# A change to a kernel

A Trainium2 kernel in Tile for eight cores. Each change is traced through the code before it is run; then its result is given, and at the end why.

## The inputs

From the reference program:

~~~python
D_MODEL = 1024
BATCH = 1
SEQ = 1024
DEPTH = 4
CTX_LEN = 256
GRID_W = 64
N_MIXERS = 3
WIDTH = D_MODEL
POOL_WINDOWS = (2, 4, 8, 16)
N_POOL_GROUPS = 4
POOL_GROUP = WIDTH // N_POOL_GROUPS
HEAD_DIM = 64
N_HEADS = WIDTH // HEAD_DIM
WIN_ROWS_MAX = 8
WIN_COLS = 16
CONV_WIDTH = 3
EPS = 1e-6
N_POOL_LAYERS = (DEPTH + 2) // 3
N_NA_LAYERS = (DEPTH + 1) // 3
N_CONV_LAYERS = DEPTH // 3
kernel_name = "hybrid_pool_natten_shortconv_dit"
_drawn_inputs = setup_float32
def setup_float32(seed: int = 0) -> dict:
    key = jax.random.key(0)
    ks = jax.random.split(key, 20)
    nrm = jax.random.normal
    d, w = D_MODEL, WIDTH
    return {
        "x": nrm(ks[0], (BATCH, SEQ, d), jnp.float32),
        "c": nrm(ks[1], (BATCH, d), jnp.float32),
        "ctx": nrm(ks[2], (BATCH, CTX_LEN, d), jnp.float32),
        "c_ctx": nrm(ks[3], (d,), jnp.float32),
        "norm_g": 1.0 + 0.02 * nrm(ks[4], (DEPTH, d), jnp.float32),
        "ada_w": 0.5 * d ** -0.5 * nrm(ks[5], (DEPTH, d, 3 * d), jnp.float32),
        "ada_b": 0.01 * nrm(ks[6], (DEPTH, 3 * d), jnp.float32),
        "pool_w_in": d ** -0.5 * nrm(ks[7], (N_POOL_LAYERS, d, 2 * w), jnp.float32),
        "pool_w_grp": POOL_GROUP ** -0.5 * nrm(ks[8], (N_POOL_LAYERS, N_POOL_GROUPS, POOL_GROUP, POOL_GROUP), jnp.float32),
        "pool_scale": 1.0 + 0.1 * nrm(ks[9], (N_POOL_LAYERS, w), jnp.float32),
        "pool_w_out": w ** -0.5 * nrm(ks[10], (N_POOL_LAYERS, w, d), jnp.float32),
        "na_w_in": d ** -0.5 * nrm(ks[11], (N_NA_LAYERS, d, 4 * w), jnp.float32),
        "na_rpb": 0.1 * nrm(ks[12], (N_NA_LAYERS, N_HEADS, 2 * WIN_ROWS_MAX - 1, 2 * WIN_COLS - 1), jnp.float32),
        "na_w_out": w ** -0.5 * nrm(ks[13], (N_NA_LAYERS, w, d), jnp.float32),
        "conv_w_in": d ** -0.5 * nrm(ks[14], (N_CONV_LAYERS, d, 4 * w), jnp.float32),
        "conv_dw": CONV_WIDTH ** -0.5 * nrm(ks[15], (N_CONV_LAYERS, CONV_WIDTH, w), jnp.float32),
        "conv_db": 0.01 * nrm(ks[16], (N_CONV_LAYERS, w), jnp.float32),
        "conv_w_out": w ** -0.5 * nrm(ks[17], (N_CONV_LAYERS, w, d), jnp.float32),
        "final_g": 1.0 + 0.02 * nrm(ks[18], (d,), jnp.float32),
    }
def setup_float32(seed=0):
    import zlib
    import numpy as np
    out = dict(_drawn_inputs(seed))
    spreads = {}
    factors = {'ctx': 2.981,
     'norm_g': 4.291,
     'ada_b': 3.778,
     'na_rpb': 8.0,
     'conv_db': 64.0,
     'final_g': 8.147}
    for name, (base, spread) in spreads.items():
        noise = np.random.default_rng([zlib.crc32(name.encode()), seed]).standard_normal(out[name].shape)
        drawn = base * np.exp(spread * noise) if base else spread * noise
        out[name] = __import__('jax').numpy.asarray(drawn.astype(out[name].dtype))
    for name, factor in factors.items():
        out[name] = (out[name] * factor).astype(out[name].dtype)
    return out
def setup_inputs():
    return {k: jnp.asarray(v).astype(jnp.bfloat16) for k, v in setup_float32(0).items()}
~~~

## The kernel

This version passes the check below. Parts that the changes do not touch are left out, as marked.

~~~python
import numpy as np
import ml_dtypes
import concourse.bass as bass
from concourse import mybir
from concourse.kernels.custom_comms.operand import get_peer_info
from concourse.libnrt import PhysicalAddress
BF = mybir.dt.bfloat16
H = mybir.dt.float16
F32 = mybir.dt.float32
ALU = mybir.AluOpType
ACTF = mybir.ActivationFunctionType
AX = mybir.AxisListType
GROUP = [list(range(8))]
EPS = 1e-6
WINDOWS = (2, 4, 8, 16)
NEG = -30000.0
def input_shard_spec():
    eight = ("core_a", "core_b", "hbm")
    return {
        "ada_w": (None, None, eight),
        "ada_b": (None, eight),
        "na_rpb": (None, eight, None, None),
    }
def _pool_tables(length, n):
# ... lines 25 to 27 left out
    for r in range(8):
        t0 = r * n
        for g, w in enumerate(WINDOWS):
            for o in range(n):
                t = t0 + o
                lo, hi = max(t - w // 2, 0), min(t + w // 2, length)
                for s in range(lo, hi):
                    v = 1.0 / (hi - lo)
# ... lines 36 to 43 left out
def _mask_tables():
    col = np.full((128, 4, 32), NEG, np.float32)
    row = np.full((128, 12), NEG, np.float32)
    starts = (0, 8, 24, 32)
    for p in range(128):
        ri, c = (p % 64) // 16, p % 16
        for cb in range(4):
            q = cb * 16 + c
            lo = min(max(q - 8, 0), 48) - starts[cb]
            col[p, cb, lo:lo + 16] = 0.0
        row[p, ri:ri + 8] = 0.0
    return col, row
def _side_start(r):
    return 32 * r - 8 * ((r + 7) // 8) - 8 * (r // 7)
def _perm():
    m = np.zeros((128, 128), np.float32)
    for p in range(128):
        h, ri, c = p // 64, (p % 64) // 16, p % 16
        m[h * 64 + (3 - ri) * 16 + (15 - c), p] = 1.0
    return m
def _bf(a):
    return np.ascontiguousarray(a).astype(ml_dtypes.bfloat16)
def _h(a):
    return np.ascontiguousarray(a).astype(np.float16)
def _logical_cores(node):
    found = [PhysicalAddress.from_phys(i, node_id=node) for i in range(128)]
    return {pa.to_logical(): pa for pa in found}
def kernel(tc, ins, outs):
# ... lines 72 to 103 left out
    with (
        tc.tile_pool(name="const", bufs=1) as cp,
        tc.tile_pool(name="wts", bufs=1) as wp,
        tc.tile_pool(name="acts", bufs=1) as ap_,
        tc.tile_pool(name="small", bufs=2) as sp,
        tc.tile_pool(name="dscr", bufs=1, space=bass.MemoryType.DRAM) as dp,
        tc.psum_pool(name="ps", bufs=2) as pp,
        tc.manual_schedule(engines={mybir.EngineType.PE, mybir.EngineType.Activation, mybir.EngineType.SP, mybir.EngineType.DVE, mybir.EngineType.Pool}),
    ):
        xin, cin = ins["x"][0], ins["ctx"][0]
        recent = []
        def wdma(dst, src, after=None):
            d = nc.sync.dma_start(out=dst, in_=src)
            sync = mybir.DependencyInfo(mybir.DependencyClass.Sync, mybir.DependencyReason.DATA)
            if len(recent) >= 5:
                tc.add_manual_dep(d.ins, recent[-5], sync, reason="bounded queue")
            if after is not None:
                tc.add_manual_dep(d.ins, after, sync, reason="behind the exchange")
            recent.append(d.ins.name)
        def load_ada(l, between=None, after=None):
            t = wp.tile([128, 8, 384], BF, name="ada", bufs=2)
            v = ins["ada_w"][l].rearrange("(k p) n -> p k n", p=128)
            for k in range(0, 8, 4):
                wdma(t[:, k:k + 4, :], v[:, k:k + 4, :], after)
                after = None
                if between is not None and k == 0:
                    between()
            return t
        ones = cp.tile([128, 128], H, name="ones")
        dve.memset(ones[:], 1.0)
        wz = ap_.tile([128, 512], BF, name="wz", tag="gs")
        dve.memset(wz[:], 0.0)
        hc0 = ap_.tile([128, 1024], BF, name="hc0", tag="hc")
        dve.memset(hc0[:], 0.0)
        ident = cp.tile([128, 128], H, name="ident")
        c_in = sp.tile([16, 128], BF, name="c_in", tag="p", bufs=6)
        ctan = sp.tile([128, 16], F32, name="ctan")
# ... lines 141 to 144 left out
        prm_a = sp.tile([44, 128], BF, name="prm_a", tag="p", bufs=6)
# ... lines 146 to 148 left out
        tabt = cp.tile([128, 864], H, name="tabt")
        nc.gpsimd.dma_start(out=tabt[:], in_=tab_d[bass.ds(p_pid * 128, 128), :])
        at_ = {}
        def own_index():
            p = nc.sync.partition_id()
            at_.update(own=p, next=(p + 1) % 8, prev=(p + 7) % 8, side=p * 32 - ((p + 7) // 8 + p // 7) * 8)
        ada0 = load_ada(0, own_index)
        sp_pid, s_next, s_prev = at_["own"], at_["next"], at_["prev"]
        xb = ap_.tile([128, 1024], BF, name="xb")
# ... lines 158 to 161 left out
        mhalf = cp.tile([128, 1], F32, name="mhalf")
        pool.memset(mhalf[:], -0.5)
        def load_half(src, src0, after=None, free=0):
            t = wp.tile([128, 8, 1024], BF, name="w16", bufs=4)
            v = src.rearrange("(k p) n -> p k n", p=128)
            for s in range(0, 1024, 512):
                for k in range(0, 8, 2):
                    wdma(t[:, k:k + 2, s:s + 512], v[:, k:k + 2, src0 + s:src0 + s + 512], after if free == 0 else None)
                    free -= 1
            return t
        def load_wout(src, after=None):
            t = wp.tile([128, 8, 1024], BF, name="wout", bufs=2)
            v = src.rearrange("(k p) n -> p k n", p=128)
            for k in range(8):
                wdma(t[:, k:k + 1, :], v[:, k:k + 1, :], after)
                after = None
            return t
        def load_grp(j):
            t = wp.tile([128, 4, 2, 256], BF, name="wgrp", bufs=1)
            for g in range(0, 4, 2):
                wdma(t[:, g:g + 2].rearrange("p g k n -> p (g k) n"), ins["pool_w_grp"][j, g:g + 2].rearrange("g (k p) n -> p (g k) n", p=128))
            return t
        w0u = load_half(ins["pool_w_in"][0], 0)
        w0g = load_half(ins["pool_w_in"][0], 1024)
        prm_b = sp.tile([48, 128], BF, name="prm_b", tag="p", bufs=6)
        cb_ = ap_.tile([32, 1024], BF, name="cb_")
        rdram = dp.tile([2, 512], BF, name="rdram")
        mflat = ap_.tile([128, 392], BF, name="mflat", tag="recvk")
        restt = ap_.tile([128, 268], H, name="restt", tag="tG")
# ... lines 191 to 206 left out
        def warm(n, src):
            ps = pp.tile([128, 512], F32, name="warm", tag="s2")
            for _ in range(n):
                pe.matmul(ps[:, 0:src.shape[1]], ones[:], src[:], start=True, stop=True)
        def condition():
            warm(6, wz)
            c_ps = pp.tile([128, 512], F32, name="mm")
            pe.matmul(c_ps[:, 0:16], c_in[:], ident[0:16, 0:16], start=True, stop=True)
            cpr = sp.tile([128, 16], F32, name="cpr")
            dve.tensor_copy(cpr[:], c_ps[:, 0:16])
            act.activation(ctan[:], cpr[:], ACTF.Tanh, scale=0.5)
            csl = sp.tile([128, 16], F32, name="csl")
            dve.scalar_tensor_tensor(csl[:], ctan[:], 1.0, cpr[:], op0=ALU.add, op1=ALU.mult)
            dve.tensor_scalar(cst[:].rearrange("p k w -> p w k"), csl[:].rearrange("p (w k) -> p w k", w=2), 0.5, None, op0=ALU.mult)
            warm(2, wz)
        cst = cp.tile([128, 8, 2], H, name="cst")
        prm = cp.tile([128, 92], F32, name="prm")
        hprm = cp.tile([128, 48], F32, name="hprm")
        def params(src, p0, p1):
            ps = pp.tile([128, 512], F32, name="pt")
            pe.matmul(ps[:, 0:p1 - p0], src[:], ident[0:p1 - p0, 0:p1 - p0], start=True, stop=True)
            dve.tensor_copy(prm[:, p0:p1], ps[:, 0:p1 - p0])
        def mod_part(l, wt, send, i, before_add=None):
            ps = pp.tile([128, 512], F32, name="pt")
            for t in range(3):
                for k in range(8):
                    pe.matmul(ps[:, 2 * t:2 * t + 2], wt[:, k, t * 128:(t + 1) * 128], cst[:, k, :], start=k == 0, stop=k == 7)
            if before_add is not None:
                before_add()
            dve.tensor_tensor(
                send[:, i * 6:(i + 1) * 6].rearrange("p (t w) -> p t w", w=2),
                ps[:, 0:6].rearrange("p (t w) -> p t w", w=2),
                prm[:, 32 + 3 * l:35 + 3 * l].unsqueeze(2).broadcast_to([128, 3, 2]),
                op=ALU.add,
            )
        def mod_share(layers, send):
            m = len(layers) * 6
            allm = sp.tile([128, 8, 18], F32, name="mall", tag=f"mall{layers[0]}", bufs=1)
            with tc.collective(replica_groups=GROUP, shared_outs=[allm[:, :, 0:m]], sems=1) as cc:
                inc = cc.remote_dma_broadcast_einops(allm[:, :, 0:m], send[:, 0:m], remote_sem=cc.sems[0], repeat="R p f -> S p R f")
                cc.wait_inc(cc.sems[0], inc, acquire=[allm[:, :, 0:m]])
            def take():
                out_ = {}
                for i, l in enumerate(layers):
                    md = cp.tile([128, 24, 2], F32, name=f"md{l}")
                    dve.tensor_copy(md[:].rearrange("p (R t) w -> p R (t w)", t=3), allm[:, :, i * 6:(i + 1) * 6])
                    out_[l] = {}
                    for w in range(2 if l < 2 else 1):
                        a = cp.tile([128, 8], F32, name=f"a{l}{w}")
                        dve.scalar_tensor_tensor(a[:], md[:, 8:16, w], 1.0, prm[:, 8 * l:8 * l + 8], op0=ALU.add, op1=ALU.mult)
                        out_[l][w] = (a, md[:, 0:8, w], md[:, 16:24, w])
                return out_
            return take
        def gate_eye(gcol):
            dg = sp.tile([128, 8, 128], H, name="dg", bufs=1)
            pool.tensor_tensor(dg[:], ident[:].unsqueeze(1).broadcast_to([128, 8, 128]), gcol.unsqueeze(2).broadcast_to([128, 8, 128]), op=ALU.mult)
            return dg
        def gate_row(l, w, gcol, dg=None):
            rows = 128 if w == 0 else 32
            dg = dg or gate_eye(gcol)
            gt = ap_.tile([rows, 1024], H, name=f"gate{l}{w}", tag=f"gate{l if w == 0 else 2}", bufs=1)
            gp = pp.tile([128, 1024], F32, name="s2")
            for hh in range(2):
                pe.matmul(gp[0:rows, hh * 512:(hh + 1) * 512], ones[:, 0:rows], dg[:, hh * 4:(hh + 1) * 4, :].rearrange("p a b -> p (a b)"), start=True, stop=True)
            act.copy(gt[:], gp[0:rows, :])
            return gt
        SEGS = ((0, 512), (512, 768), (768, 1024))
        def rms(src, rows, name, segs=((0, 1024),), aside=None):
            junk = sp.tile([128, 1024], BF, name="junk", bufs=1)
            ss = sp.tile([rows, 3], F32, name="ss" + name)
            r = sp.tile([rows, 1], F32, name="rs" + name)
            for i, (c0, c1) in enumerate(segs):
                act.activation(junk[0:rows, c0:c1], src[:, c0:c1], ACTF.Square, accum_out=ss[:, i:i + 1])
                if aside is not None:
                    aside(c0, c1)
            if len(segs) == 1:
                dve.tensor_scalar(ss[:, 0:1], ss[:, 0:1], 1024 * EPS, None, op0=ALU.add)
            else:
                dve.scalar_tensor_tensor(ss[:, 1:2], ss[:, 0:1], 1024 * EPS, ss[:, 1:2], op0=ALU.add, op1=ALU.add)
                dve.tensor_tensor(ss[:, 0:1], ss[:, 1:2], ss[:, 2:3], op=ALU.add)
            pool.tensor_tensor(r[:], ss[:, 0:1], mhalf[0:rows, :], op=ALU.pow)
            return r
        def exchange_edges(x, eb):
            sends = [(x[0:8, :], eb[0:8]), (x[120:128, :], eb[32:40])]
            with tc.collective(replica_groups=GROUP, shared_outs=[v for _, v in sends], sems=len(sends)) as cc:
                for (src, v), sm in zip(sends, cc.sems):
                    inc = cc.remote_dma_broadcast_einops(v, src, remote_sem=sm, repeat="R p f -> S p R f")
                    cc.wait_inc(sm, inc, acquire=[v])
        def take_edges(hc, eb):
            for off, slot in ((0, v_next), (32, v_prev)):
                dve.tensor_copy(hc[off:off + 8, :], eb[off:off + 8, bass.ds(slot, 1), :].rearrange("p a f -> p (a f)"))
        def ends(v, n):
            return bass.AP(v.tensor, v.offset, [list(v.ap[0]), [n, 4], [n - 8, 2], [1, 8]])
        def pool_layer(j, x, c, hc, mods, wu, wgt, wg, wo, eb=None, after_u=None, within_g=None, fold=None, fold_late=None):
            nt = 160 if c is not None else 128
            tx = ap_.tile([128, 640], H, name="tx", tag="tx")
            hw = 224 if c is not None else 64
            th_ = ap_.tile([128, hw], H, name="thx", tag="sendq" if c is not None else "thx")
            if c is not None:
                first_mods()
                take0 = mod_share([0], send0)
            rx = rms(x, 128, "x", ((0, 1024),) if c is not None else SEGS)
            if c is None:
# ... lines 310 to 312 left out
            if c is not None:
                rh = rms(hc, 128, "h")
                mods.update(take0()[0])
                (ac, bc, _) = mods[1]
                dve.tensor_scalar(th_[:], tabt[:, 640:640 + hw], rh[:], None, op0=ALU.mult)
                small_loads()
            (ax, bx, _) = mods[0]
            hD = ap_.tile([128, 8, 4, nt], H, name="hD", tag="big1")
            hI = ap_.tile([128, 8, nt], H, name="hI", tag="tA")
            mixed_in = ap_.tile([128, 8, nt], H, name="uD", tag="tB")
            gs = ap_.tile([128, 8, nt], H, name="gs")
            at = ap_.tile([128, 8, nt], H if j == 0 else BF, name="at")
            if c is None:
                xr = ap_.tile([128, 1024], H, name="xr", tag="xb")
# ... lines 327 to 330 left out
            def stage_i():
                for k in range(8):
                    ks = slice(k * 128, (k + 1) * 128)
                    t = pp.tile([128, 512], F32, name="ti", tag="pt" if k % 2 else "mm")
                    pe.matmul(t[:, 0:128], x[:, ks], tx[:, 512:640], start=True, stop=True, skip_group_check=True)
                    if k % 2 or c is not None:
                        dve.tensor_scalar(hI[:, k, 0:128], t[:, 0:128], ax[:, k:k + 1], bx[:, k:k + 1], op0=ALU.mult, op1=ALU.add)
                    else:
                        act.activation(hI[:, k, 0:128], t[:, 0:128], ACTF.Identity, bias=bx[:, k:k + 1], scale=ax[:, k:k + 1])
            def stage_d():
                for k in range(8):
                    ks = slice(k * 128, (k + 1) * 128)
                    t = pp.tile([128, 512], F32, name="td", tag="s2" if k % 2 else "pt" if c is None else "mm")
                    xd = t[:, 0:512].rearrange("p (g t) -> p g t", g=4)
                    pe.matmul(t[:, 0:512], x[:, ks], tx[:, 0:512], start=True, stop=False, skip_group_check=True)
                    if c is not None:
                        ti = pp.tile([128, 512], F32, name="ti", tag="pt")
# ... lines 348 to 356 left out
            def side_d(k):
                ks = slice(k * 128, (k + 1) * 128)
                tq = pp.tile([128, 512], F32, name="pt")
                pe.matmul(tq[:, 0:160], hc[:, ks], th_[:, 64:224], start=True, stop=True, skip_group_check=True)
                cd = tq[:, 0:128].rearrange("p (g t) -> p g t", g=4)
                dve.tensor_scalar(hD[:, k, :, 128:160], cd, ac[:, k:k + 1], None, op0=ALU.mult)
                dve.tensor_scalar(hI[:, k, 128:160], tq[:, 128:160], ac[:, k:k + 1], bc[:, k:k + 1], op0=ALU.mult, op1=ALU.add)
            def stage_u():
                for g in range(4):
                    ps = pp.tile([128, 512], F32, name="mm")
                    for e in range(2):
                        n = 2 * g + e
                        for k in range(8):
                            pe.matmul(ps[:, e * 128:(e + 1) * 128], wu[:, k, n * 128:(n + 1) * 128], hD[:, k, g, 0:128], start=k == 0, stop=k == 7)
                        if c is not None:
                            side_d(n)
                    act.copy(mixed_in[:, 2 * g:2 * g + 2, 0:128], ps[:, 0:256].rearrange("p (a t) -> p a t", a=2))
            def side_u():
                ps = pp.tile([128, 512], F32, name="mm")
                for n in range(8):
                    for k in range(8):
                        pe.matmul(ps[:, n * 32:(n + 1) * 32], wu[:, k, n * 128:(n + 1) * 128], hD[:, k, n // 2, 128:160], start=k == 0, stop=k == 7)
                act.copy(mixed_in[:, :, 128:160], ps[:, 0:256].rearrange("p (a t) -> p a t", a=8))
            def stage_g(within, groups=range(4), between=None):
                for g in groups:
                    within(g)
                    ps = pp.tile([128, 512], F32, name="mm")
# ... lines 384 to 389 left out
                    th = sp.tile([128, 2 * nt], F32, name="th")
                    act.activation(th[:], ps[:, 0:2 * nt], ACTF.Tanh, scale=0.5)
                    dve.scalar_tensor_tensor(gs[:, 2 * g:2 * g + 2, :].rearrange("p a t -> p (a t)"), th[:], 1.0, ps[:, 0:2 * nt], op0=ALU.add, op1=ALU.mult)
            def mix(g):
                ps2 = pp.tile([128, 512], F32, name="ym", tag="mm" if g % 2 else "pt")
                for e in range(2):
                    for cc_ in range(2):
                        pe.matmul(ps2[:, e * nt:(e + 1) * nt], wg[:, g, cc_, e * 128:(e + 1) * 128], mixed_in[:, 2 * g + cc_, :], start=cc_ == 0, stop=cc_ == 1)
                for e in range(2):
                    n = 2 * g + e
                    dve.scalar_tensor_tensor(at[:, n, :], ps2[:, e * nt:(e + 1) * nt], hprm[:, 8 * j + n:8 * j + n + 1], gs[:, n, :], op0=ALU.mult, op1=ALU.mult)
            def mix_out(wo, keep=None):
                y = [pp.tile([128, 512], F32, name="y", tag=tag) for tag in ("s2", "s2", "pt")]
                def part(ns, q):
                    (a, b) = SEGS[q]
                    for n in ns:
                        pe.matmul(y[q][:, 0:b - a], at[:, n, 0:128], wo[:, n, a:b], start=n == 0 and keep is None, stop=n == 7)
# ... lines 407 to 411 left out
                for q in range(3):
                    part(range(2), q)
                mix(3)
                for q in range(3):
                    part(range(2, 8), q)
                return y
            if c is None:
# ... lines 419 to 430 left out
        def out_proj(at, wo, late=False):
            parts = [pp.tile([128, 512], F32, name="y", tag=tag) for tag in ("s2", "mm", "pt")]
            every_n = range(8)
            order = [(0, range(6)), (1, range(6)), (2, range(2)), (0, (6, 7)), (1, (6, 7)), (2, range(2, 8))] if late else [(q, every_n) for q in range(3)]
            for q, ns in order:
                (a, b) = SEGS[q]
                for n in ns:
                    pe.matmul(parts[q][:, 0:b - a], at[:, n, 0:128], wo[:, n, a:b], start=n == 0, stop=n == 7)
            return parts
        def side_out(at, wo):
            y = pp.tile([128, 1024], F32, name="s2")
            for n in range(8):
                for k in range(8):
                    pe.matmul(y[:, n * 32:(n + 1) * 32], wo[:, k, n * 128:(n + 1) * 128], at[:, k, 128:160], start=k == 0, stop=k == 7)
            return y[:, 0:256].rearrange("p (k t) -> p k t", k=8)
        def residual(y, gate, src, rows, folded=()):
            xn_ = ap_.tile([rows, 1024], H, name=f"res{rows}", tag="resx" if rows == 128 else "tV", bufs=2 if rows == 128 else 1)
            for (a, b), ps in zip(SEGS, y):
                if (a, b) in folded:
                    dve.tensor_tensor(xn_[:, a:b], ps[0:rows, 0:b - a], src[:, a:b], op=ALU.add)
                    continue
                tmp = sp.tile([128, 512], H, name="rtmp")
                dve.tensor_tensor(tmp[0:rows, 0:b - a], ps[0:rows, 0:b - a], gate[:, a:b], op=ALU.mult)
                dve.tensor_tensor(xn_[:, a:b], tmp[0:rows, 0:b - a], src[:, a:b], op=ALU.add)
            return xn_
        def fold_gate(eng, wo, gate, ks, a, b):
            for k in ks:
                eng.tensor_tensor(wo[:, k, a:b], wo[:, k, a:b], gate[:, a:b], op=ALU.mult)
        mods0 = {}
        send0 = sp.tile([128, 18], F32, name="msend", bufs=2)
        def first_mods():
            condition()
            mod_part(0, ada0, send0, 0, lambda: params(prm_a, 0, 44))
            warm(5, wz)
            warm(1, xb[:, 0:512])
        sendm = sp.tile([128, 18], F32, name="msend", bufs=2)
        rmaskt = cp.tile([128, 12], H, name="rmaskt")
        joff = (8, 0, 0, -8)
        Tall = ap_.tile([128, 4, 28, 32], BF, name="Tall")
# ... lines 470 to 472 left out
        def after_u():
            params(prm_b, 44, 92)
            dve.tensor_scalar(hprm[:], prm[:, 44:92], 0.5, None, op0=ALU.mult)
            ps = pp.tile([128, 512], F32, name="pt")
            for k in range(8):
                pe.matmul(ps[:, k * 32:(k + 1) * 32], cb_[:, k * 128:(k + 1) * 128], ident[0:32, 0:32], start=True, stop=True)
            side["cT"] = ap_.tile([128, 8, 32], H, name="cT", tag="gate2")
            act.copy(side["cT"][:].rearrange("p k t -> p (k t)"), ps[:, 0:256])
        def bias_table():
            mps = pp.tile([128, 512], F32, name="pt")
            pe.matmul(mps[:, 0:392], restt[:, 0:128], mflat[:], start=True, stop=True)
            mtab = ap_.tile([128, 392], F32, name="mtab", tag="recvv")
# ... lines 485 to 487 left out
            for cb in range(4):
                def mview(i0, n):
                    o = 8 + joff[cb] + i0 * 31
                    m = mtab[:]
                    return bass.AP(m.tensor, m.offset + o, [list(m.ap[0]), [31, n], [1, 32]])
                cm = cmaskt[:, cb, :].unsqueeze(1).broadcast_to([128, 12, 32])
                pool.tensor_tensor(T1[:, cb], mview(0, 12), cm, op=ALU.add)
# ... lines 495 to 497 left out
        def within_g(g):
            if g == 1:
                gates0[0] = gate_row(0, 0, mods0[0][2])
            if g == 2:
                mod_part(1, ada1, sendm, 0)
                later.append(mod_share([1], sendm))
                bias_table()
        at, y = pool_layer(0, xb, cb_, hc0, mods0, w0u, w0g, g0, wo0, None, after_u, within_g)
        wq = load_half(ins["na_w_in"][0], 0)
        wk = load_half(ins["na_w_in"][0], 1024)
        wv = load_half(ins["na_w_in"][0], 2048)
        wg = load_half(ins["na_w_in"][0], 3072)
        x1 = residual(y, gates0[0], xb, 128)
        mods = {}
        def scaled_eye(r, rows, name):
            t = ap_.tile([rows, rows], H, name="se" + name, tag="tx" if rows == 128 else "thx")
            dve.tensor_scalar(t[:], tabt[0:rows, 512:512 + rows], r[:], None, op0=ALU.mult)
            return t
        hT = ap_.tile([128, 8, 160], H, name="hT")
        ex = scaled_eye(rms(x1, 128, "x", SEGS), 128, "x")
        yc = side_out(at, wo0)
        warm(6, x1[:, 0:512])
        mods.update(later[0]())
        def hidden(w, src, e, c0, n):
            (a, b, _) = mods[1][w]
            for k in range(8):
                ks = slice(k * 128, (k + 1) * 128)
                ps = pp.tile([128, 512], F32, name="pt" if k % 2 else "mm")
                pe.matmul(ps[:, 0:n], src[:, ks], e[:], start=True, stop=True)
                if k % 2:
                    dve.tensor_scalar(hT[:, k, c0:c0 + n], ps[:, 0:n], a[:, k:k + 1], b[:, k:k + 1], op0=ALU.mult, op1=ALU.add)
                else:
                    act.activation(hT[:, k, c0:c0 + n], ps[:, 0:n], ACTF.Identity, bias=b[:, k:k + 1], scale=a[:, k:k + 1])
        hidden(0, x1, ex, 0, 128)
        c1 = ap_.tile([128, 8, 32], H, name="c1", tag="tV")
        spread = lambda v: v.unsqueeze(2).broadcast_to([128, 8, 32])
        ctmp = sp.tile([128, 512], H, name="rtmp")
        ctv = ctmp[:, 0:256].rearrange("p (k t) -> p k t", k=8)
        dve.tensor_tensor(ctv, yc, spread(mods0[1][2]), op=ALU.mult)
        dve.tensor_tensor(c1[:], ctv, side["cT"][:], op=ALU.add)
        csq = sp.tile([128, 1024], BF, name="junk", bufs=1)
        act.activation(csq[:, 0:256], c1[:].rearrange("p k t -> p (k t)"), ACTF.Square)
        def proj(wt, nt, scale, send, hooks={}, late={}):
            for n in range(0, 8, 2):
                hooks.get(n, lambda: None)()
                ps = pp.tile([128, 512], F32, name="mm")
                for e in range(2):
                    for k in range(8):
                        pe.matmul(ps[:, e * nt:(e + 1) * nt], wt[:, k, (n + e) * 128:(n + e + 1) * 128], hT[:, k, 0:nt], start=k == 0, stop=k == 7)
                dst = send[:, n:n + 2, :].rearrange("p a t -> p (a t)")
                if (n // 2) % 2:
                    act.mul(dst, ps[:, 0:2 * nt], scale)
                else:
                    dve.tensor_scalar(dst, ps[:, 0:2 * nt], scale, None, op0=ALU.mult)
                late.get(n, lambda: None)()
        def to_heads(send, recv, cc, sem):
            inc = cc.remote_dma_broadcast_einops(recv[:], send[:], remote_sem=sem, rearrange="R p S f -> S p R f")
            cc.wait_inc(sem, inc, acquire=[recv[:]])
        cr = sp.tile([32, 2], F32, name="cr", bufs=1)
        crd = sp.tile([32, 32], H, name="crd", bufs=1)
        crow = {}
        def ctx_scale():
            ps = pp.tile([128, 512], F32, name="pt")
            for k in range(8):
                pe.matmul(ps[0:32, 0:1], csq[:, k * 32:(k + 1) * 32], ones[:, 0:1], start=k == 0, stop=k == 7)
            dve.tensor_scalar(cr[:, 0:1], ps[0:32, 0:1], 1024 * EPS, None, op0=ALU.add)
            pool.tensor_tensor(cr[:, 1:2], cr[:, 0:1], mhalf[0:32, :], op=ALU.pow)
            dve.tensor_scalar(crd[:], tabt[0:32, 512:544], cr[:, 1:2], None, op0=ALU.mult)
        def ctx_spread():
            crow[0] = pp.tile([128, 512], F32, name="pt")
            pe.matmul(crow[0][:, 0:32], ones[0:32, :], crd[:], start=True, stop=True)
        def hidden_ctx():
            (a, b, _) = mods[1][1]
            hc1 = hT[:, :, 128:160]
            dve.tensor_tensor(hc1, c1[:], crow[0][:, 0:32].unsqueeze(1).broadcast_to([128, 8, 32]), op=ALU.mult)
            dve.tensor_tensor(hc1, hc1, spread(a[:]), op=ALU.mult)
            dve.tensor_tensor(hc1, hc1, spread(b), op=ALU.add)
        QB = ap_.tile([128, 16, 128], H, name="QB", tag="big1")
        pool.memset(QB[:], 0.0)
        vT = ap_.tile([128, 8, 160], H, name="recvv")
        kT = ap_.tile([128, 8, 160], H, name="recvk")
        qT = ap_.tile([128, 8, 128], H, name="recvq")
        sv_ = ap_.tile([128, 8, 160], H, name="sendv", tag="tA")
        sk_ = ap_.tile([128, 8, 160], H, name="sendk", tag="tB")
        sq_ = ap_.tile([128, 8, 128], H, name="sendq")
        gs = ap_.tile([128, 8, 160], H, name="gs")
        th_ins = {}
        def gate_proj(n):
            ps = pp.tile([128, 512], F32, name="mm")
            for e in range(2):
                for k in range(8):
                    pe.matmul(ps[:, e * 128:(e + 1) * 128], wg[:, k, (n + e) * 128:(n + e + 1) * 128], hT[:, k, 0:128], start=k == 0, stop=k == 7)
            th = sp.tile([128, 256], F32, name="th4", tag="th")
            th_ins[n] = act.activation(th[:], ps[:, 0:256], ACTF.Tanh, scale=0.5)
            return lambda: dve.scalar_tensor_tensor(gs[:, n:n + 2, 0:128], th[:].rearrange("p (a t) -> p a t", a=2), 1.0, ps[:, 0:256].rearrange("p (a t) -> p a t", a=2), op0=ALU.add, op1=ALU.mult)
        def tok4(t, r0, nrow, c0, w):
            v = t[:, r0 // 2:(r0 + nrow) // 2, 0:128].rearrange("p r (s c) -> p r s c", s=2)
            return v[:, :, :, c0:c0 + w]
        starts = (0, 8, 24, 32)
        qrows = qT[:].rearrange("p r (s c) -> p (r s) c", s=2)
        def spread_q(h, eng):
            for rb in range(4):
                src = qrows[h * 64:(h + 1) * 64, rb * 4:(rb + 1) * 4, :].rearrange("p r (b c) -> p b r c", b=4)
                dst = QB[h * 64:(h + 1) * 64, rb * 4:(rb + 1) * 4, h * 64:(h + 1) * 64].rearrange("p b (r c) -> p b r c", r=4)
                eng.tensor_copy(dst, src)
        V = ap_.tile([128, 18, 128], H, name="V", tag="tV")
        vG = ap_.tile([128, 18, 128], H, name="vG", tag="tG")
        def regroup_v():
            for cb in range(4):
                (dve if cb < 3 else pool).tensor_copy(
                    vG[:, cb * 4:cb * 4 + 4, :].rearrange("p g (r c) -> p (g r) c", r=4).rearrange("p (a b) c -> p a b c", b=2),
                    tok4(vT, 0, 16, starts[cb], 32),
                )
            pool.tensor_copy(vG[:, 16:18, :].rearrange("p a (r c) -> p (a r) c", c=32), vT[:, :, 128:160])
        def values_ready(a0, a1):
            ps = pp.tile([128, 512], F32, name="mm")
            for a in range(a0, a1):
                pe.matmul(ps[:, (a - a0) * 128:(a - a0 + 1) * 128], vG[:, a, :], ident[:], start=True, stop=True)
            (act.copy if a0 % 8 == 0 else dve.tensor_copy)(V[:, a0:a1, :].rearrange("p a t -> p (a t)"), ps[:, 0:(a1 - a0) * 128])
        oT = ap_.tile([128, 16, 64], H, name="oT", tag="xb")
        tiles = []
        for rb in range(4):
            for cb in range(4):
                nr = 8 if rb in (0, 3) else 12
                tiles.append(dict(rb=rb, cb=cb, nr=nr, kr0=(0, 0, 4, 8)[rb], tab=(T0, T1, T1, T3)[rb], nl=nr // 4, lw=nr * 32, nch=nr // 4 + 2))
        def scores(d):
            rb, cb, lw = d["rb"], d["cb"], d["lw"]
            s = pp.tile([128, 1024], F32, name="s2")
            loc = s[:, 512 - lw:512]
            q = QB[:, rb * 4 + cb, :]
            pe.matmul(loc, ident[:], d["tab"][:, cb].rearrange("p r j -> p (r j)"), start=True, stop=False)
            pe.matmul(loc, q, tok4(kT, d["kr0"], d["nr"], starts[cb], 32), start=False, stop=True)
            pe.matmul(s[:, 512:768], q, kT[:, :, 128:160], start=True, stop=True)
            sv = s[:, 512 - lw:768]
            nm = sp.tile([128, 1], F32, name="nm", bufs=3)
            d["red"] = dve.tensor_reduce(nm[:], sv, axis=AX.X, op=ALU.max, negate=True)
            d["sv"], d["nm"] = sv, nm
        def weigh(d):
            lw, sv, nm = d["lw"], d["sv"], d["nm"]
            d["p"] = sp.tile([128, 640], H, name="p", bufs=6)
            d["sm"] = sp.tile([128, 1], F32, name="sm", bufs=6)
            return act.activation(d["p"][:, 0:lw + 256], sv, ACTF.Exp, bias=nm[:], accum_out=d["sm"][:])
        def normalise(d):
            rc_ = sp.tile([128, 1], F32, name="rc_", bufs=6)
            dve.reciprocal(rc_[:], d["sm"][:])
            p = d["p"][:, 0:d["lw"] + 256]
            pool.tensor_scalar(p, p, rc_[:], 0.5, op0=ALU.mult, op1=ALU.mult)
        def turn(d):
            pT = sp.tile([128, 5, 128], H, name="pT", bufs=3)
            pt = pp.tile([128, 1024], H, name="pt")
            n = d["nch"] * 128
            for c in range(d["nch"]):
                pe.transpose(pt[:, c * 128:(c + 1) * 128], d["p"][:, c * 128:(c + 1) * 128], ident[:])
            (act.copy if d["cb"] % 2 else dve.tensor_copy)(pT[:].rearrange("p a t -> p (a t)")[:, 0:n], pt[:, 0:n])
            d["pT"] = pT
        pair = {}
        def values(d):
            cb, nch, nl = d["cb"], d["nch"], d["nl"]
            if cb % 2 == 0:
                pair["o"] = pp.tile([128, 512], F32, name="mm")
            o = pair["o"][:, cb % 2 * 128:cb % 2 * 128 + 128]
            for c in range(nch):
                vt = V[:, cb * 4 + d["kr0"] // 4 + c, :] if c < nl else V[:, 16 + c - nl, :]
                pe.matmul(o, vt, d["pT"][:, c, :], start=c == 0, stop=c == nch - 1)
        def gather(d):
            rb, cb = d["rb"], d["cb"]
            if cb % 2 == 0:
                return
            for h in range(2):
                hs = slice(h * 64, (h + 1) * 64)
                src = pair["o"][hs, 0:256].rearrange("p (e q) -> p e q", e=2)[:, :, hs].rearrange("p e (r c) -> p r e c", r=4)
                dst = oT[hs, rb * 4:(rb + 1) * 4, (cb - 1) * 16:(cb + 1) * 16].rearrange("p r (e c) -> p r e c", e=2)
                dve.tensor_copy(dst, src)
        loads = {}
        def score(i):
            scores(tiles[i])
            weigh(tiles[i])
        with tc.collective(replica_groups=GROUP, shared_outs=[kT[:], qT[:]], sems=2) as cc:
            proj(wq, 128, 0.125, sq_, {2: ctx_scale, 4: lambda: (ctx_spread(), hidden_ctx())})
            dg1 = gate_eye(mods[1][0][2])
            to_heads(sq_, qT, cc, cc.sems[0])
            for cb in range(4):
                dve.tensor_tensor(T1[:, cb], T1[:, cb], rmaskt[:].unsqueeze(2).broadcast_to([128, 12, 32]), op=ALU.add)
            proj(wk, 160, 1.0, sk_)
            spread_q(1, pool)
            spread_q(0, dve)
            to_heads(sk_, kT, cc, cc.sems[1])
        with tc.collective(replica_groups=GROUP, shared_outs=[vT[:]], sems=1) as cc:
            gate1 = gate_row(1, 0, mods[1][0][2], dg1)
            proj(wv, 160, 1.0, sv_, late={4: lambda: scores(tiles[0])})
            to_heads(sv_, vT, cc, cc.sems[0])
            ex0 = weigh(tiles[0]).ins.name
        score(1)
        normalise(tiles[0])
        ada2, ada3 = load_ada(2, after=ex0), load_ada(3)
        wo1 = load_wout(ins["na_w_out"][0], ex0)
        part = gate_proj(0)
        score(2)
        part()
        normalise(tiles[1])
        regroup_v()
        part = gate_proj(2)
        score(3)
        part()
        normalise(tiles[2])
        LAG = 5
        for i in range(4, 17 + LAG):
            if LAG <= i < 16 + LAG:
                turn(tiles[i - LAG])
            if i < 16:
                score(i)
            if i == 4:
                values_ready(0, 4)
                values_ready(4, 8)
                values_ready(8, 12)
            if i == 5:
                values_ready(12, 16)
                values_ready(16, 18)
            if i > LAG:
                values(tiles[i - LAG - 1])
            if i <= 16:
                normalise(tiles[i - 1])
            if i > LAG:
                gather(tiles[i - LAG - 1])
            if i == 7:
                part()
            if i in (6, 16 + LAG):
                part = gate_proj(4 if i == 6 else 6)
            if i in (7, 8):
                mod_part(i - 5, (ada2, ada3)[i - 7], sendm, i - 7)
            if i == 9:
                take23 = mod_share([2, 3], sendm)
            if i == 17:
                fold_gate(pool, wo1, gate1, range(2), 512, 1024)
        part()
        mods.update(take23())
        cw = ins["conv_w_in"][0]
        wcg = load_half(cw, 3072)
        wcb = load_half(cw, 0)
        wcc = load_half(cw, 1024, th_ins[6].ins.name, 2)
        oA = ap_.tile([128, 8, 128], H, name="oA", tag="cb_")
        with tc.collective(replica_groups=GROUP, shared_outs=[oA[:]], sems=1) as cc:
            inc = cc.remote_dma_broadcast_einops(oA[:], oT[:].rearrange("p (s r) c -> p s (r c)", s=8), remote_sem=cc.sems[0], rearrange="R p S f -> S p R f")
            cc.wait_inc(cc.sems[0], inc, acquire=[oA[:]])
        fold_gate(pool, wo1, gate1, range(2, 4), 512, 1024)
        fold_gate(dve, wo1, gate1, range(4, 8), 512, 1024)
        at = ap_.tile([128, 8, 160], H, name="at")
        for n in range(0, 8, 4):
            got = dve.tensor_tensor(at[:, n:n + 4, 0:128], oA[:, n:n + 4, :], gs[:, n:n + 4, 0:128], op=ALU.mult)
        wcv = load_half(cw, 2048, got.ins.name)
        wo2 = load_wout(ins["conv_w_out"][0])
        wo3 = load_wout(ins["pool_w_out"][1])
        y = out_proj(at, wo1)
        x2 = residual(y, gate1, x1, 128, SEGS[1:])
        warm(8, x2[:, 0:512])
        ex = scaled_eye(rms(x2, 128, "x", SEGS), 128, "x")
        hT = ap_.tile([128, 8, 130], H, name="hT2", tag="hT")
        (a, b, _) = mods[2][0]
        for k in range(8):
            ks = slice(k * 128, (k + 1) * 128)
            ps = pp.tile([128, 512], F32, name="pt" if k % 2 else "mm")
            pe.matmul(ps[:, 0:128], x2[:, ks], ex[:], start=True, stop=True)
            if k % 2:
                dve.tensor_scalar(hT[:, k, 1:129], ps[:, 0:128], a[:, k:k + 1], b[:, k:k + 1], op0=ALU.mult, op1=ALU.add)
            else:
                act.activation(hT[:, k, 1:129], ps[:, 0:128], ACTF.Identity, bias=b[:, k:k + 1], scale=a[:, k:k + 1])
        es = sp.tile([128, 2, 8], H, name="es", bufs=1)
        dve.tensor_copy(es[:, 0, :], hT[:, :, 1])
        dve.tensor_copy(es[:, 1, :], hT[:, :, 128])
        eb = ap_.tile([128, 10, 16], H, name="eb")
        pool.memset(eb[:, 0, :], 0.0)
        pool.memset(eb[:, 9, :], 0.0)
        with tc.collective(replica_groups=GROUP, shared_outs=[eb[:, 1:9, :]], sems=1) as cc:
            inc = cc.remote_dma_broadcast_einops(eb[:, 1:9, :], es[:].rearrange("p a k -> p (a k)"), remote_sem=cc.sems[0], repeat="R p f -> S p R f")
            cc.wait_inc(cc.sems[0], inc, acquire=[eb[:, 1:9, :]])
        bgs = ap_.tile([128, 8, 128], BF, name="bgs", tag="recvq")
        for n in range(0, 8, 2):
            ps = pp.tile([128, 512], F32, name="mm")
            for e in range(4):
                c0 = (n + e % 2) * 128
                wt = wcb if e >= 2 else wcg
                for k in range(8):
                    pe.matmul(ps[:, e * 128:(e + 1) * 128], wt[:, k, c0:c0 + 128], hT[:, k, 1:129], start=k == 0, stop=k == 7)
            th = sp.tile([128, 256], F32, name="th2", tag="th")
            act.activation(th[:], ps[:, 0:256], ACTF.Tanh, scale=0.5)
            g2 = sp.tile([128, 256], F32, name="g2", tag="rtmp")
            dve.scalar_tensor_tensor(g2[:], th[:], 1.0, ps[:, 0:256], op0=ALU.add, op1=ALU.mult)
            if n == 2:
                gate2 = gate_row(2, 0, mods[2][0][2])
            if n == 4:
                gate3 = gate_row(3, 0, mods[3][0][2])
            dve.tensor_tensor(bgs[:, n:n + 2, :].rearrange("p a t -> p (a t)"), g2[:], ps[:, 256:512], op=ALU.mult)
            if n == 6:
                fold_gate(dve, wo2, gate2, range(2), 512, 1024)
            if n == 2:
                dve.tensor_copy(hT[:, :, 0], eb[:, bass.ds(v_pid, 1), 8:16].rearrange("p a k -> p (a k)"))
                dve.tensor_copy(hT[:, :, 129], eb[:, bass.ds(v_pid + 2, 1), 0:8].rearrange("p a k -> p (a k)"))
        hc = ap_.tile([128, 1024], H, name="hc")
        pool.memset(hc[:], 0.0)
        at = ap_.tile([128, 8, 160], BF, name="at")
        cvs = {}
        def conv_taps(n):
            cv = cvs.pop(n)
            t1 = sp.tile([128, 128], F32, name="t1", tag="p", bufs=6)
            wcol = lambda t: hprm[:, 16 + t * 8 + n:16 + t * 8 + n + 1]
            act.activation(t1[:], cv[:, 1:129], ACTF.Identity, bias=hprm[:, 40 + n:41 + n], scale=wcol(1))
            dve.scalar_tensor_tensor(t1[:], cv[:, 0:128], wcol(0), t1[:], op0=ALU.mult, op1=ALU.add)
            dve.scalar_tensor_tensor(t1[:], cv[:, 2:130], wcol(2), t1[:], op0=ALU.mult, op1=ALU.add)
            (pool if n < 6 else dve).tensor_tensor(at[:, n, 0:128], t1[:], bgs[:, n, :], op=ALU.mult)
        for n in range(8):
            ps = pp.tile([128, 512], F32, name="pt" if n % 2 else "mm")
            for e in range(2):
                wt = wcv if e else wcc
                for k in range(8):
                    pe.matmul(ps[:, e * 130:(e + 1) * 130], wt[:, k, n * 128:(n + 1) * 128], hT[:, k, :], start=k == 0, stop=k == 7)
            cg = sp.tile([128, 130], F32, name="cg", tag="p", bufs=6)
            act.copy(cg[:], ps[:, 0:130])
            cv = sp.tile([128, 130], F32, name="cv", tag="p", bufs=6)
            dve.tensor_tensor(cv[:], cg[:], ps[:, 130:260], op=ALU.mult)
            cvs[n] = cv
            if n:
                conv_taps(n - 1)
            if n < 6:
                fold_gate(dve, wo2, gate2, (n + 2,), 512, 1024)
        conv_taps(7)
        fold_gate(pool, wo3, gate3, range(4), 512, 1024)
        y = out_proj(at, wo2, True)
        x3 = residual(y, gate2, x2, 128, SEGS[1:])
        warm(8, x3[:, 0:512])
        eb3 = wp.tile([128, 8, 1024], H, name="w16", bufs=4)
        w3g = load_half(ins["pool_w_in"][1], 1024)
        g3 = load_grp(1)
        w3u = load_half(ins["pool_w_in"][1], 0)
        fing = ap_.tile([128, 1024], BF, name="fing", tag="recvv")
        nc.sync.dma_start(out=fing[:], in_=ins["final_g"][:].partition_broadcast(128))
        at, y = pool_layer(1, x3, None, hc, mods[3], w3u, w3g, g3, wo3, eb3, fold=lambda: fold_gate(pool, wo3, gate3, range(8), 0, 512), fold_late=lambda: fold_gate(dve, wo3, gate3, range(4, 8), 512, 1024))
        xf = ap_.tile([128, 1024], F32, name="xf", tag="big1")
        junk = sp.tile([128, 1024], BF, name="junk", bufs=1)
        ss = sp.tile([128, 3], F32, name="ssx")
        r = sp.tile([128, 1], F32, name="rsx")
        for i, ((c0, c1), ps) in enumerate(zip(SEGS, y)):
            act.activation(junk[:, c0:c1], ps[:, 0:c1 - c0], ACTF.Square, scale=1 / 32, accum_out=ss[:, i:i + 1])
            if i == 2:
                dve.tensor_tensor(ss[:, 0:1], ss[:, 1:2], ss[:, 2:3], op=ALU.add)
            dve.tensor_tensor(xf[:, c0:c1], ps[:, 0:c1 - c0], fing[:, c0:c1], op=ALU.mult)
            if i == 1:
                dve.scalar_tensor_tensor(ss[:, 1:2], ss[:, 0:1], EPS, ss[:, 1:2], op0=ALU.add, op1=ALU.add)
        pool.tensor_tensor(r[:], ss[:, 0:1], mhalf[:], op=ALU.pow)
        fin = ap_.tile([128, 1024], BF, name="fin", tag="recvk")
        dve.tensor_scalar(fin[:, 0:640], xf[:, 0:640], r[:], None, op0=ALU.mult)
        act.mul(fin[:, 640:1024], xf[:, 640:1024], r[:])
        every = wp.tile([128, 8, 1024], BF, name="w16", bufs=4)
        rows = out.rearrange("(r p) f -> p r f", p=128)
        with tc.collective(replica_groups=GROUP, shared_outs=[every[:]], sems=7) as cc:
            for arm in tc.SwitchCoreId([mybir.EngineType.Pool, mybir.EngineType.SP, mybir.EngineType.Activation]):
                rank = arm.logical % 8
                cores = [on_node[arm.node_id_4][arm.logical - rank + r] for r in range(8)]
                if rank:
                    to = get_peer_info(arm.pa, cores[0])
                    cc.remote_dma(every[:, rank, :], fin[:], remote_sem=cc.sems[rank - 1], pid=to.peer_pid, routing_id=to.peer_routing_id, dma_engine_mask=to.peer_dma_mask)
                else:
                    cc.wait_entry_barrier(synchronizes=[every[:]])
                    nc.sync.dma_start(out=rows[:, 0, :], in_=fin[:])
                    for r in (1, 3, 4, 5, 2, 7, 6):
                        inc = get_peer_info(cores[r], cores[0]).peer_dma_mask.bit_count()
                        cc.wait_inc(cc.sems[r - 1], inc, acquire=[every[:, r, :]])
                        (nc.scalar if r % 2 and r > 1 else nc.sync).dma_start(out=rows[:, r, :], in_=every[:, r, :])
~~~

## The check

Each version is built for the chip and then run in the instruction-level simulator with its race detector on. The run must end, and the outputs must be finite and agree with the reference within bounds. A version can fail by a data race, a semaphore race, a deadlock, NaN or inf, wrong values, a read of memory that it has not written, or a refusal by the build. The simulator fills memory that was never written with NaN and refuses most reads of bytes that still belong to an earlier tile. Tile gives a tile its slot at its first write; tiles of one tag take their slots in the order in which the code first writes them, while other ready work may be reordered; a deadlock over slots is found when the kernel is built. The race detector takes semaphore waits and drains, with what follows from them, as order. Queue order serves between TensorE's matmuls and transposes, except in the row-tile case below; on another engine it does not order a compute instruction's write after an earlier compute instruction's read, whatever the distance. It also counts as data races, when nothing orders them, two engines on one PSUM bank and 32-partition quadrant, reads included; two matmuls from different row tiles of one tiling mode into one bank and quadrant; and two Pool instructions in which different Q7 cores both read or both write the same 16 partitions, the cores being counted from each operand's start partition. A wait on an engine's compute instruction covers its earlier compute instructions. Most reads of SBUF or PSUM bytes last written under another tensor's name are refused, padding included.

## Change 1, to the kernel above

~~~diff
--- before.py
+++ after.py
@@ -700,37 +700,41 @@
         score(3)
         part()
         normalise(tiles[2])
-        LAG = 5
-        for i in range(4, 17 + LAG):
-            if LAG <= i < 16 + LAG:
-                turn(tiles[i - LAG])
+        turned = valued = 0
+        for i in range(4, 21):
+            upto = min(16, i - 4 + (i > 9) + (i > 12))
+            fresh = list(range(turned, upto))
+            for t in fresh[:1]:
+                turn(tiles[t])
             if i < 16:
                 score(i)
+            for t in fresh[1:]:
+                turn(tiles[t])
             if i == 4:
+                values_ready(16, 18)
                 values_ready(0, 4)
+            if i == 5:
                 values_ready(4, 8)
                 values_ready(8, 12)
-            if i == 5:
+            if i == 6:
                 values_ready(12, 16)
-                values_ready(16, 18)
-            if i > LAG:
-                values(tiles[i - LAG - 1])
+            ready = list(range(valued, turned))
+            for t in ready[:-1]:
+                values(tiles[t])
+                gather(tiles[t])
+            if ready:
+                values(tiles[ready[-1]])
             if i <= 16:
                 normalise(tiles[i - 1])
-            if i > LAG:
-                gather(tiles[i - LAG - 1])
-            if i == 7:
-                part()
-            if i in (6, 16 + LAG):
-                part = gate_proj(4 if i == 6 else 6)
-            if i in (7, 8):
-                mod_part(i - 5, (ada2, ada3)[i - 7], sendm, i - 7)
-            if i == 9:
-                take23 = mod_share([2, 3], sendm)
+            if ready:
+                gather(tiles[ready[-1]])
+            turned, valued = max(turned, upto), turned
             if i == 17:
                 fold_gate(pool, wo1, gate1, range(2), 512, 1024)
-        part()
-        mods.update(take23())
+        assert valued == 16
+        parts = [gate_proj(4), gate_proj(6)]
+        mod_part(2, ada2, sendm, 0)
+        mod_part(3, ada3, sendm, 1)
         cw = ins["conv_w_in"][0]
         wcg = load_half(cw, 3072)
         wcb = load_half(cw, 0)
@@ -739,15 +743,19 @@
         with tc.collective(replica_groups=GROUP, shared_outs=[oA[:]], sems=1) as cc:
             inc = cc.remote_dma_broadcast_einops(oA[:], oT[:].rearrange("p (s r) c -> p s (r c)", s=8), remote_sem=cc.sems[0], rearrange="R p S f -> S p R f")
             cc.wait_inc(cc.sems[0], inc, acquire=[oA[:]])
+        for part in parts:
+            part()
+        take23 = mod_share([2, 3], sendm)
         fold_gate(pool, wo1, gate1, range(2, 4), 512, 1024)
-        fold_gate(dve, wo1, gate1, range(4, 8), 512, 1024)
         at = ap_.tile([128, 8, 160], H, name="at")
         for n in range(0, 8, 4):
             got = dve.tensor_tensor(at[:, n:n + 4, 0:128], oA[:, n:n + 4, :], gs[:, n:n + 4, 0:128], op=ALU.mult)
+        fold_gate(dve, wo1, gate1, range(4, 8), 512, 1024)
         wcv = load_half(cw, 2048, got.ins.name)
         wo2 = load_wout(ins["conv_w_out"][0])
         wo3 = load_wout(ins["pool_w_out"][1])
         y = out_proj(at, wo1)
+        mods.update(take23())
         x2 = residual(y, gate1, x1, 128, SEGS[1:])
         warm(8, x2[:, 0:512])
         ex = scaled_eye(rms(x2, 128, "x", SEGS), 128, "x")
~~~

### Trace

1. Hunks in order.
   - Loop: `LAG` gives way to `turned`/`valued`. This changes when `turn` (PSUM tag `pt`, SBUF tag `pT` bufs=3), `values`/`gather` (tag `mm`, `pair["o"]`) and `values_ready` run.
   - `gate_proj(4)` and `gate_proj(6)` (tags `mm`, `th`) and both `mod_part` calls (tag `pt`, `sendm`) move behind the loop.
   - `part()` for both, and `mod_share([2, 3], sendm)`, move behind the `oA` collective.
   - The DVE `fold_gate` on `wo1[4:8]` moves behind the `at` products.
   - `take23()` moves behind `out_proj(at, wo1)`.

2. Loop trips by hand; `ready` uses the old `turned`, and `valued` takes that old value.
   - i=4: upto 0, nothing turned or valued.
   - i=5: turn 0. i=6: turn 1, values 0. i=7: turn 2, values 1. i=8: turn 3, values 2. i=9: upto 5, turn 4, values 3.
   - i=10: upto 7, turn 5, score 10, turn 6, values 4.
   - i=11: upto 8, turn 7, values 5 and 6. i=12: turn 8, values 7.
   - i=13: upto 11, turn 9 and 10, values 8. i=14: turn 11, values 9 and 10.
   - i=15: turn 12, values 11. i=16: turn 13, values 12. i=17: turn 14, values 13. i=18: turn 15, values 14.
   - i=19: upto min(16,17)=16, values 15, so `valued` is 16. i=20: empty, still 16.
   All sixteen tiles go through once and `assert valued == 16` holds.

3. Does any `turn` precede its normalisation? `normalise(tiles[i - 1])` runs at i. The closest cases are turn 6 at i=10 (normalised at 7), turn 10 at 13 (normalised at 11), turn 13 at 16 (at 14), turn 14 at 17 (at 15) and turn 15 at 18 (at 16). Each has its `pool.tensor_scalar(p, p, ...)` earlier in the code.

4. Can `pT` with bufs=3 deadlock? Turn 6 at i=10 comes before values 4, so 4, 5 and 6 are live; slot 3 was freed by values 3 at i=9. Turn 7 at i=11 needs pT 4, read by values 4 at i=10. Turn 10 at i=13 needs pT 7, read at i=12; live are 8, 9, 10. Turn 11 at i=14 needs pT 8, read at i=13. Turn 12 at i=15 needs pT 9, read at i=14. The count reaches exactly three, and each release lies earlier on the PE queue than the transpose that wants the slot.

5. Tag `p`, bufs=6: score i needs p of i-6 turned. Score 5 fills the sixth slot with 0 to 5. Score 6 wants p 0, turned at i=5; score 10 wants p 4, turned at i=9; score 15 wants p 9, turned at i=13. `sm` and `rc_` end at `normalise`, so their six slots suffice; `nm` is unchanged.

6. Is `V` written before use? Tile 0 at i=6 reads V[0], V[1], V[16], V[17]: `values_ready(16, 18)` and `(0, 4)` ran at i=4. Tile 1 at i=7 reads from V[4], written at i=5; tile 2 at i=8 from V[8], written at i=5; tile 3 at i=9 from V[12], written at i=6. Tile 4 at i=10 reads V[0..2]. `vG` is complete from `regroup_v()` before the loop. For a0=16 the engine is still ACT, since 16 % 8 is 0.

7. Does `pair["o"]` get replaced before its gather? At i=11, tile 5 (cb=1) fills columns 128 to 255 and `gather(tiles[t])` runs before values 6 (cb=2) makes a new `mm` tile. At i=14, tile 9 (cb=1) likewise precedes 10. Pair (6,7) is gathered at i=12, and (14,15) at i=19. Two slots serve: at i=6 one goes to `values_ready(12, 16)` and the next to tile 0.

   The second `start=True` in that bank clears bits, not data, as the Trainium skill states on PSUM; the even half has finished its accumulation by then, so its sums survive. The DVE read of one pair and the PE writes of the next are on different banks, or wait through the slot.

8. PSUM `pt`: two `turn` calls in a trip each take one bank (1024 fp16 is 2 KiB) and release it after the copy, so two buffers rotate with no later instruction needed. `s2` is used as before.

9. `parts = [gate_proj(4), gate_proj(6)]`: both `mm` slots and both `th` slots are held until the parts run. The `mm` slots come from finished pairs and the `th` slots from `gate_proj(0)` and `(2)`, whose `part()` ran before the loop. Between them and `part()` only `mod_part` allocates PSUM, under `pt`. The next `mm` writer is `out_proj`, after `for part in parts`. Each lambda closes over its own call's `n`, `th`, `ps`, so no late binding mixes 4 with 6. `th_ins[6]` exists before `wcc` uses it.

10. `gs` columns 4 to 7 are written by the parts on DVE before the second product `at[:, 4:8]` reads them. Those are tracked tile accesses, and the first product reads only 0 to 3. The values match the original, since `gs` has no other writer here.

11. `mod_part(2, ada2, sendm, 0)` and `mod_part(3, ada3, sendm, 1)` fill `sendm[:, 0:12]`; `mod_share` sends m=12. The earlier send for layer 1 read columns 0 to 5 of the same tile, a tracked read finished long before. `ada2`, `ada3` have two slots and no new loader competes. The tag `mall2` is fresh.

12. Could moving the exchange hang cores against each other? Every core runs the same order: oA, then modulation, then `eb`. Nothing that oA's send needs (`oT`, gathered by i=19) waits on the modulation. `wcc` waits on the tanh of `gate_proj(6)`, which waits on no exchange; `wcv` waits on `got`, which follows oA. `wo3` waits for `out_proj(at, wo1)` to free its slot, and that needs `at`, `wo1` and the folds, all ahead in their queues. The modulation exchange precedes `wo3` in the code, whichever engine issues it. Pool's fold of rows 2 to 3 may sit behind the modulation wait, which only costs time.

13. The moved DVE fold still precedes `out_proj` in the code, so the PE reads folded columns 512 to 1024. That matches `SEGS[1:]` in `residual`. Rows 0 to 1 are folded at i=17 and 2 to 3 by Pool, each once.

14. `take23()` runs after `out_proj`. The first use of `mods[2]` is `(a, b, _) = mods[2][0]`, after `residual`; `mods[3]` comes later. `allm` is acquired inside `mod_share` before `md` copies it, and `md`, `a` sit in `cp` with their own names as before. No SBUF grows.

15. Weighing. No trip reads an unturned, unnormalised or unwritten tile, and slot counts peak at the limit without passing it. The riskiest new access is the `pT` write in turn 6 at i=10, ahead of values 4; values 3 at i=9 closes it by freeing the slot. The residual doubt is how the builder treats the adjacent oA and modulation collectives, though their order is uniform across cores. The forecast is that the version passes.

Verdict before the run: it passes the check (chance of passing: 86 in 100).

### Result

The version passed the check.

## Why change 1 passed

A near version read memory that it had not written, or went out of bounds:

~~~text
concourse.bass_interp.WorkerFailure: Worker process crashed during simulation: 1 (exit code 1), 2 (exit code 1), 3 (exit code 1), 4 (exit code 1), 5 (exit code 1), 6 (exit code 1), 7 (exit code 1), 8 (exit code 1)
Worker 1 raised RuntimeError: Attempt to read data for psum tensor mm_1490 (id: 108) accessed memory that's potentially conflicting with
- mm_1400 (line 657, id: 99)
(The other workers' errors are in this exception's `raised`, and on stderr.)
~~~

From that version to this one:

~~~diff
--- before.py
+++ after.py
@@ -720,10 +720,13 @@
                 values_ready(12, 16)
             ready = list(range(valued, turned))
-            for t in ready:
+            for t in ready[:-1]:
                 values(tiles[t])
+                gather(tiles[t])
+            if ready:
+                values(tiles[ready[-1]])
             if i <= 16:
                 normalise(tiles[i - 1])
-            for t in ready:
-                gather(tiles[t])
+            if ready:
+                gather(tiles[ready[-1]])
             turned, valued = max(turned, upto), turned
             if i == 17:
~~~

The place most easily broken is `pair["o"]`. An even `cb` makes a fresh tile in `values`; an odd `cb` makes `gather` read `pair["o"][hs, 0:256]`. The new schedule twice puts an odd tile and the following even tile in one trip: `ready` is [5, 6] at i=11 and [9, 10] at i=14. The passing loop calls `gather(tiles[t])` for `ready[:-1]` directly after `values(tiles[t])`, so tile 5 is gathered before `values(tiles[6])` rebinds the name.

The near version ran every `values` first and every `gather` after. At i=11, `gather(tiles[5])` would then read the tile just made for 6, where only columns 0 to 127 had been written. Columns 128 to 255 of that slot still belonged to an earlier `mm` tile, and the gather of 5 would also have taken tile 6's data. The message fits: a read of `mm_1490` conflicting with `mm_1400`, likely this gather and, with two buffers, likely the pair of tiles 2 and 3. It names no reading instruction.

The deciding order is in the code; the rule that refuses bytes of an earlier tile is the simulator's, shown by the message. The kernel before the change ran one `values` and one `gather` per trip, so the name could not be rebound in between.

On a chip. No chip run of this version is shown, and a pass in the simulator leaves that open.

The trace in hindsight. Step 7 decided it: it gathers 5 before 6 takes a new `mm` tile, and 9 before 10. Four statements are false, all harmless.
Step 3: "The closest cases are turn 6 at i=10 (normalised at 7)"; that gap is three trips, while turns 11 (at 14, normalised at 12) and 12 (at 15, normalised at 13) have gaps of two and are not listed.
Step 4: "the transpose that wants the slot"; the transpose writes `pt`, and `pT` is first written by the ACT or DVE copy.
Step 12: "may sit behind the modulation wait"; `cc.wait_inc` without `block_collective=True` holds no engine.
Step 12 also: "which waits on no exchange"; `gate_proj(6)` reads `hT`, which needs the earlier modulation exchange of layer 1, though neither the oA nor the moved modulation exchange.
Step 15 ranked `pT` riskiest, while the near run failed on `mm`. The pass settles, for the simulator, the doubt over the adjacent collectives.

To carry over. When a loop is rescheduled so that one trip handles several items sharing a rebindable holder such as `pair["o"]`, list the items per trip and check that each read through the holder comes before the next item that rebinds it.
